# A change to a kernel

A Trainium2 kernel in raw Bass. Each change is traced through the code before it is run; then its result is given, and at the end why.

## The inputs

From the reference program:

~~~python
D_MODEL = 1024
BATCH = 1
SEQ = 256
DEPTH = 2
D_MIX = D_MODEL
CONV_CH = D_MIX // 4
CONV_WIDTH = 31
MLA_HEADS = 6
MLA_NOPE = 64
MLA_ROPE = 32
MLA_V = 64
MLA_Q_RANK = 256
MLA_KV_RANK = 128
DIFF_HEADS = 6
DIFF_HD = 32
DIFF_V = 2 * DIFF_HD
IN_COLS = 2 * CONV_CH + MLA_Q_RANK + MLA_KV_RANK + MLA_ROPE + 3 * DIFF_HEADS * DIFF_V
D_FF = 2816
N_EXPERTS = 8
TOP_K = 2
N_DENSE = (DEPTH + 1) // 2
N_MOE = DEPTH // 2
Q_BLOCK = 128
ROPE_THETA = 10000.0
RMS_EPS = 1e-6
LN_EPS = 1e-5
kernel_name = 'hybrid_conv_mla_diffattn_moe'
_drawn_inputs = setup_inputs
def setup_inputs(seed: int = 0) -> dict:
    key = jax.random.key(seed)
    ks = list(jax.random.split(key, 32))
    def nrm(shape, scale):
        return scale * jax.random.normal(ks.pop(), shape, jnp.float32)
    def gain(shape):
        return 1.0 + nrm(shape, 0.02)
    D, C, L = D_MODEL, CONV_CH, DEPTH
    return {
        'x': nrm((BATCH, SEQ, D), 1.0),
        'attn_norm': gain((L, D)),
        'w_in': nrm((L, D, IN_COLS), D ** -0.5),
        'b_glu': nrm((L, 2 * C), 0.02),
        'w_dw': nrm((L, CONV_WIDTH, C), CONV_WIDTH ** -0.5),
        'b_dw': nrm((L, C), 0.02),
        'conv_ln_g': gain((L, C)),
        'conv_ln_b': nrm((L, C), 0.02),
        'w_pw': nrm((L, C, C), C ** -0.5),
        'b_pw': nrm((L, C), 0.02),
        'q_norm': gain((L, MLA_Q_RANK)),
        'w_uq': nrm((L, MLA_Q_RANK, MLA_HEADS * (MLA_NOPE + MLA_ROPE)), MLA_Q_RANK ** -0.5),
        'kv_norm': gain((L, MLA_KV_RANK)),
        'w_ukv': nrm((L, MLA_KV_RANK, MLA_HEADS * (MLA_NOPE + MLA_V)), MLA_KV_RANK ** -0.5),
        'lambda_q1': nrm((L, DIFF_HD), 0.1),
        'lambda_k1': nrm((L, DIFF_HD), 0.1),
        'lambda_q2': nrm((L, DIFF_HD), 0.1),
        'lambda_k2': nrm((L, DIFF_HD), 0.1),
        'diff_subln': gain((L, DIFF_V)),
        'w_out': nrm((L, D_MIX, D), D_MIX ** -0.5),
        'ffn_norm': gain((L, D)),
        'w_gate_dense': nrm((N_DENSE, D, D_FF), D ** -0.5),
        'w_up_dense': nrm((N_DENSE, D, D_FF), D ** -0.5),
        'w_down_dense': nrm((N_DENSE, D_FF, D), D_FF ** -0.5),
        'w_router': nrm((N_MOE, D, N_EXPERTS), D ** -0.5),
        'w_gate_exp': nrm((N_MOE, N_EXPERTS, D, D_FF), D ** -0.5),
        'w_up_exp': nrm((N_MOE, N_EXPERTS, D, D_FF), D ** -0.5),
        'w_down_exp': nrm((N_MOE, N_EXPERTS, D_FF, D), D_FF ** -0.5),
        'final_norm': gain((D,)),
    }
def setup_inputs(seed=0):
    import zlib
    import numpy as np
    out = dict(_drawn_inputs(seed))
    spreads = {}
    factors = {'b_glu': 3.384,
     'conv_ln_g': 3.262,
     'conv_ln_b': 9.226,
     'q_norm': 8.0,
     'kv_norm': 7.732,
     'final_norm': 26.765,
     'b_pw': 6.217,
     'diff_subln': 4.838,
     'ffn_norm': 3.218}
    for name, (base, spread) in spreads.items():
        noise = np.random.default_rng([zlib.crc32(name.encode()), seed]).standard_normal(out[name].shape)
        drawn = base * np.exp(spread * noise) if base else spread * noise
        out[name] = __import__('jax').numpy.asarray(drawn.astype(out[name].dtype))
    for name, factor in factors.items():
        out[name] = (out[name] * factor).astype(out[name].dtype)
    return out
~~~

## The kernel

This version passes the check below. Parts that the changes do not touch are left out, as marked.

~~~python
import math
from contextlib import ExitStack
import numpy as np
import concourse.bass as bass
from concourse import mybir
ALU = mybir.AluOpType
ACT = mybir.ActivationFunctionType
AX = mybir.AxisListType
F32 = mybir.dt.float32
F32R = mybir.dt.float32r
I32 = mybir.dt.int32
U32 = mybir.dt.uint32
P = 128
D = 1024
T = 256
TT = T // P
KT = D // P
LAYERS = 2
# ... lines 19 to 26 left out
FF = 2816
NE = 8
# ... lines 29 to 38 left out
NIN = len(IN_PIECES)
NOUT = 4
FC = 256
NCH = FF // FC
NFF = 3 * NCH
PIECE = 2048
RAW_A, RAW_M, SPLIT = 4, 11, 3
NA = 2 * (NIN + NOUT) + NFF
DIRECT = (4, 5, 6, 7, 8)
NR = NA - LAYERS * len(DIRECT)
ITEMS_MAX = NE + 3
# ... lines 50 to 66 left out
CS_CENTRED = CS_TAPS + 1
CS_NORMED = CS_CENTRED + 1
CS = CS_NORMED + 3
# ... lines 70 to 75 stand in the diff
    order = [("G", 0), ("U", 0)]
    for c in range(1, NCH):
        order += [("G", c), ("U", c), ("D", c - 1)]
    return order + [("D", NCH - 1)]
ORDER = ff_order()
EW = 2 * FC
EC = (FF + EW - 1) // EW
def expert_width(c):
    return min(EW, FF - c * EW)
def expert_order():
    def up(kind, c):
        return [(kind, c, part) for part in range(expert_width(c) // FC)]
# ... lines 88 to 136 left out
def build(nc, a, out):
    with ExitStack() as ctx:
        region = [ctx]
        def sb(name, shape, dt=F32):
            return region[0].enter_context(nc.sbuf_tensor(name, shape, dt))
        def sem(name):
            return ctx.enter_context(nc.semaphore(name))
        bank = [ctx.enter_context(nc.psum_tensor(f"bank{i}", [P, 512], F32)) for i in range(8)]
# ... lines 145 to 158 left out
        half_neg = sb("half_neg", [P, 1])
# ... lines 160 to 162 left out
        upper_r = sb("upper_r", [P, P], F32R)
        ones_r = sb("ones_r", [P, P], F32R)
# ... lines 165 to 170 stand in the diff
        wq_nope = sb("wq_nope", [P, 2, HEADS, NOPE])
        wq_rope = sb("wq_rope", [P, 2, HEADS, ROPE])
# ... lines 173 to 178 left out
        dw_rows = sb("dw_rows", [LAYERS * TAPS, CONV])
        dw = sb("dw", [P, 2, LAYERS * TAPS])
        sub_g = sb("sub_g", [P, LAYERS])
        lam_in = sb("lam_in", [P, 4, LAYERS, HD])
# ... lines 183 to 187 left out
        region[0] = temps
# ... lines 189 to 214 left out
        region[0] = dense
# ... lines 216 to 221 left out
        dense.close()
        mixers.close()
        region[0] = ctx
        onehot = sb("onehot", [P, TT, P], F32R)
        onehot_t = sb("onehot_t", [P, TT, P], F32R)
        slot_i = sb("slot_i", [P, 1], U32)
# ... lines 228 to 235 stand in the diff
        idx = sb("idx", [P, TT, NE], U32)
        idf = sb("idf", [P, TT, NE])
        gap = sb("gap", [P, TT])
        e2 = sb("e2", [P, TT])
        w_top = sb("w_top", [P, 3, TT])
        oh = sb("oh", [P, 2, TT, NE])
# ... lines 242 to 250 left out
        rank = sb("rank", [P, NE])
        sel = sb("sel", [P, 3, NE])
        junk = sb("junk", [P, 15, NE])
        it_f = sb("it_f", [P, 4])
        it_i = sb("it_i", [P, 4], I32)
        pos_item = sb("pos_item", [P, TT, ITEMS_MAX + 1])
# ... lines 257 to 264 stand in the diff
        y_lo = hT_lo[:, 4:8, :].rearrange("p a b -> p (a b)")
        spare = xn[:].rearrange("p t d -> p (t d)")
# ... lines 267 to 269 left out
        xg = spare[:, 2 * EW:2 * EW + D]
# ... lines 271 to 291 left out
        piece_used = sem("piece_used")
# ... lines 293 to 305 left out
        mid_mm = sem("mid_mm")
# ... lines 307 to 333 left out
        x_upd = sem("x_upd")
# ... lines 335 to 352 left out
        yhi_done = sem("yhi_done")
        ylo_done = [sem(f"ylo_done{h}") for h in range(2)]
        scat_mm = [sem(f"scat_mm{q}") for q in range(4)]
# ... lines 356 to 360 left out
        rows_out = sem("rows_out")
        slot_mm = sem("slot_mm")
# ... lines 363 to 368 stand in the diff
        split_pieces = [n for n in range(NA) if n not in direct_pieces]
        def ring_no(n):
            return split_pieces.index(n) if n < NA else NR + n - NA
        def raw_slot(n):
            return raw_a[:, n % RAW_A, :], raw_in[n % RAW_A], 16 * (n // RAW_A + 1)
        trunk_uses = [len(range(s, NA, RAW_A)) if s < RAW_A else 0 for s in range(RAW_M)]
        def expert_slot(i, j):
            s = j % RAW_M
            tile = raw_a[:, s, :] if s < RAW_A else raw_m[:, s - RAW_A, :]
            return tile, raw_in[s], 16 * (trunk_uses[s] + j // RAW_M + 1) + i * (16 * NFF // RAW_M)
# ... lines 379 to 396 left out
        def expert_done(i, kind, c):
            return NA + E_ORDER.index((kind, c, expert_width(c) // FC - 1)) + 1 + i * NFF
# ... lines 399 to 410 left out
        def load_rows(eng, part):
# ... lines 412 to 418 left out
            for dst, src in moves[part]:
                eng.dma_start(dst, src).then_inc(early_in, 16)
        @block.sync
        def _(sp):
            for t in range(TT):
                sp.dma_start(x[:, t, :], a["x"][0, t * P:(t + 1) * P, :]).then_inc(x_in[t], 16)
            sp.dma_start(consts[:], a["table1"]).then_inc(early_in, 16)
            def load(n, src, view):
                if n >= RAW_A:
                    if n - RAW_A in direct_pieces:
                        sp.wait_ge(piece_used, n - RAW_A + 1)
                    else:
                        sp.wait_ge(lo_ready, ring_no(n - RAW_A) + 1)
                t, s, _ = raw_slot(n)
                sp.dma_start(view(t), src).then_inc(s, 16)
            def load_small(l):
                sp.dma_start(w_pw[:], a["w_pw"][l].rearrange("(k p) n -> p k n", p=P)).then_inc(small_in, 16)
                for c in range(2):
                    heads = a["w_uq"][l, c * P:(c + 1) * P, :].rearrange("p (h d) -> p h d", h=HEADS)
                    sp.dma_start(wq_nope[:, c], heads[:, :, 0:NOPE]).then_inc(small_in, 16)
                    sp.dma_start(wq_rope[:, c], heads[:, :, NOPE:QD]).then_inc(small_in, 16)
                heads = a["w_ukv"][l].rearrange("p (h d) -> p h d", h=HEADS)
                sp.dma_start(wk_nope[:], heads[:, :, 0:NOPE]).then_inc(small_in, 16)
                sp.dma_start(w_v[:], heads[:, :, NOPE:]).then_inc(small_in, 16)
            for l in range(LAYERS):
# ... lines 444 to 455 left out
                if l == 0:
                    sp.wait_ge(mid_mm, MID)
# ... lines 458 to 462 left out
            def expert_loads(e, i, first):
                for j, (kind, c, part) in enumerate(E_ORDER):
                    if first and j < RAW_A:
                        sp.wait_ge(lo_ready, ring_no(max(n for n in range(NA) if n % RAW_A == j)) + 1)
                    elif first and j < RAW_M:
                        sp.wait_ge(x_upd, 12)
                    else:
                        sp.wait_ge(lo_ready, NR + j - RAW_M + 1 + i * NFF)
                    t, s, _ = expert_slot(i, j)
                    one = bass.ds(e, 1)
                    if kind == "D":
                        f0 = c * EW + part * FC
                        src = a["w_down_exp"][0][one, f0:f0 + FC, :].rearrange("e (k p) n -> p (e k) n", p=P)
                    else:
                        w = a["w_gate_exp" if kind == "G" else "w_up_exp"][0]
                        rows = PIECE // expert_width(c) * P
# ... lines 479 to 485 stand in the diff
            n_items = sp.value_load(it_i[0:1, 0:1], min_val=NE, max_val=ITEMS_MAX)
            for j in range(3):
                e = sp.value_load(it_i[0:1, 1 + j:2 + j], min_val=0, max_val=NE - 1)
                with sp.If(n_items > NE + j):
                    expert_loads(e, NE + j, False)
            sp.wait_ge(xn_ready, TT * 2 * LAYERS + 1)
            sp.dma_start(out[0, 0:P, :], xn[:, 0, :]).then_inc(out_sent, 16)
            sp.wait_ge(out_sent, 16 * TT)
        @block.gpsimd
        def _(pool):
            nc.gpsimd.memset(ones[:], 1.0).then_inc(const_set, 1)
            nc.gpsimd.memset(half_neg[:], -0.5).then_inc(const_set, 1)
# ... lines 498 to 512 left out
            for m, name in enumerate(["lambda_q1", "lambda_k1", "lambda_q2", "lambda_k2"]):
                pool.dma_start(lam_in[:, m].rearrange("p l d -> p (l d)"),
                               a[name].rearrange("(o l) d -> o (l d)", o=1).broadcast_to([P, LAYERS * HD])
                               ).then_inc(params_in, 16)
            pool.dma_start(wr[:], a["w_router"][0].rearrange("(k p) e -> p k e", p=P)).then_inc(params_in, 16)
            for l in range(LAYERS):
                if l > 0:
                    norm_pow(2 * l)
                    pool.wait_ge(x_upd, 8)
                    zeros()
                pool.wait_ge(small_in, 16 * N_SMALL * (l + 1))
                half = ROPE // 2
# ... lines 525 to 530 stand in the diff
                norm_pow(2 * l + 1)
            pool.wait_ge(gfin_in, 16)
            pool.wait_ge(hT_mm, 16)
            for t in range(TT):
                nc.gpsimd.tensor_tensor(xn[:, t, :], xn[:, t, :], g_bc[:], ALU.mult).then_inc(h_rows, 1)
# ... lines 536 to 538 left out
            pool.dma_start(g_bc[:], a["final_norm"].rearrange("(o d) -> o d", o=1).broadcast_to([P, D])
                           ).then_inc(gfin_in, 16)
            def fetch(i, first=False):
                if not first:
                    pool.wait_ge(pad_done, i)
                pool.wait_ge(slot_ready, i + 1)
                nc.gpsimd.tensor_tensor(pool_pad[:], half_neg[:], half_neg[:], ALU.mult).then_inc(pad_done, 1)
                nc.gpsimd.indirect_dma_start(xg, None, rows_dram, bass.IndirectOffsetOnAxis(slot_i[:, 0:1], 0),
                                             bounds_check=T - 1, oob_is_err=False
                                             ).then_inc(xg_in, 16)
            pool.wait_ge(rows_out, 16 * TT)
            fetch(0, first=True)
            pool.wait_ge(items_ready, 1)
# ... lines 552 to 557 stand in the diff
        def head_of(k):
            return (k, k // 2) if k < HEADS else (2 * (5 - k // 2) + k % 2, 5 - k // 2)
        def hi_of(n):
# ... lines 561 to 564 left out
        def _(act):
            A = nc.scalar.activation
            def split(n):
# ... lines 568 to 570 left out
                if ring_no(n) >= SPLIT:
                    act.wait_ge(piece_used, split_pieces[ring_no(n) - SPLIT] + 1)
                A(hi_of(n)[:, 0:w], t[:, 0:w], ACT.Copy).then_inc(hi_ready, 1)
            def split_expert(i, j):
                t, s, v = expert_slot(i, j)
                act.wait_ge(s, v)
                act.wait_ge(piece_used, NA + j - SPLIT + 1 + i * NFF)
                A(hi_of(NA + j), t, ACT.Copy).then_inc(hi_ready, 1)
            def norm_squares(j, upd=None):
                for t in range(TT):
                    if upd is None:
                        act.wait_ge(x_in[t], 16)
                    else:
                        act.wait_ge(x_upd, upd + 2 * t + 2)
                    A(xn[:, t, :], x[:, t, :], ACT.Square, accum_out=ss[:, t:t + 1]).then_inc(sumsq, 1)
# ... lines 586 to 597 left out
            A(vecs[:], bank[4][:, 0:V_END], ACT.Copy).then_inc(setup_a, 1)
            act.wait_ge(setup_a, 1)
            for l in range(LAYERS):
# ... lines 601 to 610 left out
                if l == 0:
                    act.wait_ge(setup_t, 2)
                    A(dw[:], bank[7][:, 0:2 * LAYERS * TAPS].rearrange("p (c w) -> p c w", c=2),
                      ACT.Copy).then_inc(setup_a, 1)
# ... lines 615 to 618 left out
                def mid(g):
                    act.wait_ge(mid_mm, MID * l + g + 1)
                def mid_inc(ins):
                    ins.then_inc(mid_act, 1)
# ... lines 623 to 632 left out
                def copy_transposed(k):
# ... lines 634 to 636 left out
                    A(pt_sb[:, k % 2, :], bank[T_BANK[k % 2]][:, 0:3 * P], ACT.Copy).then_inc(pt_mla, 1)
# ... lines 638 to 642 left out
                for p in range(NIN):
# ... lines 644 to 666 left out
                    else:
                        src = b[:, 0:384].rearrange("p (t h d) -> p t h d", t=TT, h=3)
# ... lines 669 to 726 left out
                for k in range(SLOTS + 3):
# ... lines 728 to 747 left out
                    if k % 2 == 0 and 3 <= j < 6:
                        act.wait_ge(pv_mm, SLOTS * l + 2 * j + 2)
                        A(hT_hi[:, 2 + 5 - j, :], bank[O_BANK[j % 2]][:, 0:T], ACT.Copy).then_inc(cat_hi["mla"], 1)
# ... lines 751 to 786 left out
                if l == 0:
                    norm_evac(1, V_FFN)
                    for j, (kind, c) in enumerate(ORDER):
                        if j + 2 < NFF:
                            split(f0 + j + 2)
                        if kind == "G":
                            act.wait_ge(piece_used, dense_done("G", c))
                            for f in range(2):
                                A(d_g[:, f, :], bank[f][:, T:2 * T], ACT.Copy).then_inc(g_copied, 1)
                        if kind == "U":
                            act.wait_ge(piece_used, dense_done("U", c))
                            for f in range(2):
                                if c >= 1:
                                    act.wait_ge(prod_done, 2 * (c - 1) + f + 1)
                                A(d_u[:, f, :], bank[2 + f][:, T:2 * T], ACT.Copy).then_inc(u_copied, 1)
# ... lines 802 to 806 left out
                            for f in range(2):
                                act.wait_ge(prod_done, 2 * c + f + 1)
                                if c >= 2:
                                    act.wait_ge(piece_used, dense_done("D", c - 2))
                                A(d_hi[:, c % 2, f, :], d_prod[:, c % 2, f, :], ACT.Copy).then_inc(act_hi, 1)
# ... lines 812 to 814 left out
            A(lg_t[:], bank[4][0:2 * NE, 0:T], ACT.Copy).then_inc(logits_out, 1)
            for t in range(TT):
                act.wait_ge(h_rows, t + 1)
                A(ht_hi[:, t, :], xn[:, t, :], ACT.Copy).then_inc(ht_split, 1)
            act.wait_ge(route_v, RV_GAP)
            A(e2[:], gap[:], ACT.Exp).then_inc(route_a, 1)
            def first_gather_evac():
                for h in range(4):
                    act.wait_ge(gather_mm, h + 1)
                    part, b = (sel_hi, bank[6 + h]) if h < 2 else (sel_lo, bank[h - 2])
                    h0 = 4 * (h % 2)
                    A(part[:, h0:h0 + 4, :], b[:].rearrange("p (k s) -> p k s", k=4), ACT.Copy).then_inc(gathered, 1)
            def fetched_evac(i):
                for h in range(2):
                    act.wait_ge(gather_mm, 4 + 2 * i + h + 1)
# ... lines 830 to 835 stand in the diff
                    else:
                        with act.If(more):
                            split_expert(i, j + 2)
                    w = expert_width(c)
                    if kind == "G" and last_part(kind, c, part):
                        act.wait_ge(piece_used, expert_done(i, "G", c))
                        act.wait_ge(prod_done, GU0 + c + i * EC)
                        A(m_sg[:, 0:w], bank[0][:, 0:w], ACT.Silu).then_inc(sg_done, 1)
                    if kind == "U" and c == 2 and part == 0:
                        act.wait_ge(onehot_tmm, i + 1)
                        A(onehot_t[:], bank[6][:, 0:TT * P].rearrange("p (t s) -> p t s", t=TT),
                          ACT.Copy).then_inc(onehot_tdone, 1)
                    tc = transposed_after(kind, c, part)
                    if tc is not None:
                        act.wait_ge(act_t, tc + 1 + i * EC)
                        if tc >= 2:
                            act.wait_ge(piece_used, expert_done(i, "D", tc - 2))
                        nf = expert_width(tc) // P
                        A(m_hi[:, tc % 2, 0:nf, :], bank[2 + tc % 2][:, 0:nf * P].rearrange("p (f s) -> p f s", f=nf),
# ... lines 855 to 863 stand in the diff
            act.wait_ge(items_ready, 1)
# ... lines 865 to 871 stand in the diff
        def _(dve):
            V = nc.vector
            def split(n):
                w = trunk_width.get(n, PIECE)
                dve.wait_ge(hi_ready, ring_no(n) + 1)
                V.tensor_tensor(lo_of(n)[:, 0:w], raw_slot(n)[0][:, 0:w], hi_of(n)[:, 0:w].bitcast(F32),
                                ALU.subtract).then_inc(lo_ready, 1)
            def split_expert(i, j):
                dve.wait_ge(hi_ready, NR + j + 1 + i * NFF)
                V.tensor_tensor(lo_of(NA + j), expert_slot(i, j)[0], hi_of(NA + j).bitcast(F32),
                                ALU.subtract).then_inc(lo_ready, 1)
# ... lines 883 to 893 left out
            def update_and_norm(j, add):
                add(0)
                add(1)
                add(2)
                norm_ms(j, 0)
                add(3)
                norm_rows(j, 0)
                norm_ms(j, 1)
                norm_rows(j, 1)
            def norm_evac(j, g0):
                for k in range(KT):
                    dve.wait_ge(hThi_done, KT * j + 2 * (k // 2) + 2)
                    V.scalar_tensor_tensor(hT_lo[:, k, :], bank[k // 2][:, (k % 2) * T:(k % 2 + 1) * T],
                                           vecs[:, g0 + k:g0 + k + 1], hT_hi[:, k, :].bitcast(F32),
                                           ALU.mult, ALU.subtract).then_inc(hTlo_done, 1)
            def add_to_x(q, done, a, banks):
# ... lines 910 to 912 left out
                else:
                    dve.wait_ge(piece_used, done)
                V.tensor_tensor(x[:, t, n * 512:(n + 1) * 512], x[:, t, n * 512:(n + 1) * 512], banks[q][:],
                                ALU.add).then_inc(x_upd, 1)
# ... lines 917 to 922 left out
            V.tensor_scalar(neg_vecs[:], vecs[:], -1.0, None, ALU.mult).then_inc(setup_v, 1)
            for l in range(LAYERS):
# ... lines 925 to 929 left out
                def setup():
                    dve.wait_ge(params_in, 16 * N_PARAMS)
                    V.tensor_tensor(lam_prod[:], lam_in[:, 0:4:2], lam_in[:, 1:4:2], ALU.mult).then_inc(setup_v, 1)
                    dve.wait_ge(setup_v, 2)
                    V.tensor_reduce(lam_dot[:], lam_prod[:], AX.X, ALU.add).then_inc(setup_v, 1)
# ... lines 935 to 938 left out
                def setup_lambda():
# ... lines 940 to 942 left out
                    V.tensor_tensor(neg_lam[:], lam_exp[:, 1], lam_exp[:, 0], ALU.subtract).then_inc(setup_v, 1)
                    dve.wait_ge(setup_v, SETUP_V - LAYERS)
                    for m in range(LAYERS):
                        li = 0.8 - 0.6 * math.exp(-0.3 * m)
                        V.tensor_scalar(neg_lam[:, m:m + 1], neg_lam[:, m:m + 1], -li, None, ALU.add).then_inc(setup_v, 1)
# ... lines 948 to 1123 left out
                if l == 0:
                    norm_evac(1, V_FFN)
                    split(f0 + 1)
                    for j, (kind, c) in enumerate(ORDER):
# ... lines 1128 to 1134 left out
                        if kind == "U":
# ... lines 1136 to 1146 left out
                            for f in range(2):
                                dve.wait_ge(act_hi, 2 * c + f + 1)
                                V.tensor_tensor(d_lo[:, c % 2, f, :], d_prod[:, c % 2, f, :],
                                                d_hi[:, c % 2, f, :].bitcast(F32), ALU.subtract).then_inc(act_lo, 1)
# ... lines 1151 to 1159 left out
            def step(ins, wait=True):
                rv[0] += 1
                ins.then_inc(route_v, 1)
# ... lines 1163 to 1170 left out
            step(V.tensor_tensor(gap[:], m8[:, :, 1], m8[:, :, 0], ALU.subtract), wait=False)
# ... lines 1172 to 1182 left out
            step(V.tensor_scalar(less1[:], chosen[:].bitcast(F32), -1.0, None, ALU.add), wait=False)
            step(V.memset(pos_item[:], -1.0), wait=False)
# ... lines 1185 to 1209 left out
            step(V.tensor_tensor(g_item[:, :, 0:NE], gw[:, 0], gw[:, 1], ALU.add), wait=False)
            step(V.tensor_scalar(over[:], cnt[:], float(P), None, ALU.is_gt))
            step(V.tensor_tensor_scan(incl[:], ones[:, 0:NE], over[:], 0.0, ALU.mult, ALU.add))
            step(V.tensor_scalar(pos_hi[:], pos_item[:, :, 0:NE], -float(P), None, ALU.add), wait=False)
            step(V.tensor_tensor(rank[:], incl[:], over[:], ALU.subtract))
            for j in range(3):
                step(V.scalar_tensor_tensor(sel[:, j, :], rank[:], float(j), over[:], ALU.is_equal, ALU.mult),
                     wait=False)
            step(V.tensor_scalar(it_f[:, 0:1], incl[:, NE - 1:NE], float(NE), None, ALU.add))
            m = 0
            for j in range(3):
                for t in range(TT):
                    for src, dst in ((pos_hi, pos_item), (g_item, g_item)):
                        step(V.tensor_tensor_reduce(junk[:, m, :], sel[:, j, :], src[:, t, 0:NE], 1.0, 0.0, ALU.mult,
                                                    ALU.add, dst[:, t, NE + j:NE + j + 1]), wait=False)
                        m += 1
                step(V.tensor_tensor_reduce(junk[:, m, :], sel[:, j, :], iota[:, 0:NE], 1.0, 0.0, ALU.mult, ALU.add,
                                            it_f[:, 1 + j:2 + j]), wait=False)
# ... lines 1228 to 1237 stand in the diff
            def item(i, more, first=False):
                for j, (kind, c, part) in enumerate(E_ORDER):
                    if j + 2 < NFF or more is True:
                        split_expert(i, j + 2)
                    else:
                        with dve.If(more):
                            split_expert(i, j + 2)
                    w = expert_width(c)
                    if kind == "U" and last_part(kind, c, part):
                        dve.wait_ge(sg_done, GU0 + c + 1 + i * EC)
                        dve.wait_ge(piece_used, expert_done(i, "U", c))
                        dve.wait_ge(act_t, c + i * EC)
                        V.tensor_tensor(m_prod[:, 0:w], bank[1][:, 0:w], m_sg[:, 0:w], ALU.mult).then_inc(prod_done, 1)
                    tc = transposed_after(kind, c, part)
                    if tc is not None:
                        nf = expert_width(tc) // P
                        dve.wait_ge(act_hi, GU0 + tc + 1 + i * EC)
                        V.tensor_tensor(m_lo[:, tc % 2, 0:nf, :],
                                        bank[2 + tc % 2][:, 0:nf * P].rearrange("p (f s) -> p f s", f=nf),
                                        m_hi[:, tc % 2, 0:nf, :].bitcast(F32), ALU.subtract).then_inc(act_lo, 1)
                    if tc == EC - 1:
                        for h in range(2):
                            dve.wait_ge(gathered, 4 + 2 * i + h + 1)
                            V.tensor_tensor(sel_lo[:, 4 * h:4 * h + 4, :],
# ... lines 1262 to 1273 stand in the diff
                        make_onehot(i + 1)
                        dve.wait_ge(route_v, rv[0] + 1 + i)
# ... lines 1276 to 1291 stand in the diff
            def mm3(o, lh, ll, rh, rl, start, stop):
                M(o, lh, rh, start=start, stop=False)
# ... lines 1294 to 1307 left out
            for l in range(LAYERS):
# ... lines 1309 to 1323 left out
                def project(p):
# ... lines 1325 to 1357 left out
                    r.then_inc(piece_used, 1)
# ... lines 1359 to 1488 left out
                for k in range(SLOTS + 1):
# ... lines 1490 to 1513 left out
                    if k == 5:
# ... lines 1515 to 1517 left out
                        r.then_inc(mid_mm, 1)
# ... lines 1519 to 1521 left out
                if l == 0:
                    f0 = n0 + NIN + NOUT
                    for j, (kind, c) in enumerate(ORDER):
# ... lines 1525 to 1527 left out
                        if kind == "D":
# ... lines 1529 to 1540 left out
                            r.then_inc(piece_used, 1)
                        else:
                            if c >= 1:
                                pe.wait_ge(g_summed if kind == "G" else u_summed, 2 * c)
# ... lines 1545 to 1554 left out
                            r.then_inc(piece_used, 1)
# ... lines 1556 to 1573 left out
            def first_gather():
                pe.wait_ge(onehot_done, 3)
                for src, b0, parts_done in ((ht_hi, 6, ht_split), (ht_lo, 0, ht_lo_done)):
                    pe.wait_ge(parts_done, TT)
                    for h in range(2):
                        for kk in range(4):
                            k = 4 * h + kk
                            for t in range(TT):
                                r = M(bank[b0 + h][:, kk * P:(kk + 1) * P], src[:, t, k * P:(k + 1) * P],
# ... lines 1583 to 1589 left out
            def fetched_transposes(i):
                pe.wait_ge(xg_in, 16 * (i + 1))
                for h in range(2):
                    for kk in range(4):
# ... lines 1594 to 1605 stand in the diff
                  ).then_inc(scat_mm[q], 1)
            def transpose_act(i, c):
                pe.wait_ge(prod_done, GU0 + c + 1 + i * EC)
                pe.wait_ge(act_lo, GU0 + c - 1 + i * EC)
# ... lines 1610 to 1612 left out
            def item(i, first=False):
                for j, (kind, c, part) in enumerate(E_ORDER):
                    pe.wait_ge(lo_ready, NR + j + 1 + i * NFF)
                    w = expert_width(c)
                    wh, wl = expert_view(hi_of(NA + j), kind, c), expert_view(lo_of(NA + j), kind, c)
                    if kind == "D":
                        if c == EC - 2 and part == 1:
                            transpose_act(i, EC - 1)
# ... lines 1621 to 1626 stand in the diff
                                r = mm3(bank[4 + n][:], m_hi[:, c % 2, ff, :], m_lo[:, c % 2, ff, :],
                                        wh[:, f, n * 512:(n + 1) * 512], wl[:, f, n * 512:(n + 1) * 512],
                                        c == 0 and ff == 0, c == EC - 1 and f == 1)
                    else:
                        if part == 0 and c >= 1:
                            if kind == "G":
                                pe.wait_ge(sg_done, GU0 + c + i * EC)
                            else:
                                pe.wait_ge(prod_done, GU0 + c + i * EC)
                        o = bank[0 if kind == "G" else 1][:, 0:w]
                        for kk in range(PIECE // w):
                            k = part * (PIECE // w) + kk
                            if kind == "G" and c == 0 and k % 4 == 0:
                                if first:
                                    pe.wait_ge(gathered, 3 + k // 4)
                                else:
                                    pe.wait_ge(gathered_lo, k // 4 - 1 + 2 * i)
                            r = mm3(o, sel_hi[:, k, :], sel_lo[:, k, :], wh[:, kk, :], wl[:, kk, :],
                                    k == 0, k == KT - 1)
# ... lines 1646 to 1658 stand in the diff
            first_gather()
            item(0, first=True)
            pe.wait_ge(items_ready, 1)
            n_items = pe.value_load(it_i[0:1, 0:1], min_val=NE, max_val=ITEMS_MAX)
# ... lines 1663 to 1669 stand in the diff
def kernel(**inputs):
    import concourse.bacc as bacc
    from concourse.bass_utils import run_bass_kernel_spmd as run
# ... lines 1673 to 1675 left out
    a = {name: nc.dram_tensor(f"in_{name}", v.shape, F32, kind="ExternalInput").ap() for name, v in arrays.items()}
    out = nc.dram_tensor("out", (1, T, D), F32, kind="ExternalOutput").ap()
    build(nc, a, out)
    r = run(nc, [{f"in_{name}": v for name, v in arrays.items()}], core_ids=[0])
    return r.results[0]["out"]
~~~

## The check

Each version is built for the chip and then run in the instruction-level simulator with its race detector on. The run must end, and the outputs must be finite and agree with the reference within bounds. A version can fail by a data race, a semaphore race, a deadlock, NaN or inf, wrong values, a read of memory that it has not written, or a refusal by the build. The simulator fills memory that was never written with NaN and refuses most reads of bytes that still belong to an earlier tile.

## Change 1, to the kernel above

~~~diff
--- before.py
+++ after.py
@@ -70,6 +70,8 @@
 RV_GAP, RV_CHOSEN = 5, 13
 GU0 = 2 * NCH
 XU0 = 12
+Y_OUT = 17
+N_CODES = 19
 CR = 3 * HEADS
 SETUP_V = 5 + 2 * LAYERS
 def ff_order():
@@ -165,6 +167,7 @@
         wr_parts = sb("wr_parts", [P, KT, 2, NE], F32R)
         tok_r = sb("tok_r", [P, TT, 2], F32R)
         rows_dram = nc.dram_tensor("rows_dram", (T, D), F32, kind="Internal").ap()
+        y_dram = nc.dram_tensor("y_dram", (ITEMS_MAX * P, D), F32, kind="Internal").ap()
         mixers = ExitStack()
         region[0] = mixers
         w_pw = sb("w_pw", [P, 2, CONV])
@@ -228,8 +231,6 @@
         pool_pad = sb("pool_pad", [P, 1])
         g_bc = sb("g_bc", [P, D])
         raw_m = sb("raw_m", [P, RAW_M - RAW_A, PIECE])
-        ht_hi = sb("ht_hi", [P, TT, D], F32R)
-        ht_lo = sb("ht_lo", [P, TT, D], F32R)
         lg_t = sb("lg_t", [2 * NE, T])
         lg = sb("lg", [P, TT, NE])
         m8 = sb("m8", [P, TT, NE])
@@ -257,8 +258,26 @@
         g_item = sb("g_item", [P, TT, ITEMS_MAX + 1])
         p_col = sb("p_col", [P, TT])
         g_col = sb("g_col", [P, TT])
+        c_junk = sb("c_junk", [P, 8, NE])
+        c_pos = sb("c_pos", [P, TT, 2])
+        c_rank = sb("c_rank", [P, TT, 2])
+        c_over = sb("c_over", [P, TT, 2])
+        c_row = sb("c_row", [P, TT, 2])
+        c_keep = sb("c_keep", [P, TT, 2])
+        c_gate = sb("c_gate", [P, TT, 2])
+        c_end = sb("c_end", [P, 1])
+        slot_pad = sb("slot_pad", [P, 1])
+        c_idx = sb("c_idx", [P, TT * 2], U32)
         m_hi = sb("m_hi", [P, 2, 4, P], F32R)
         m_lo = sb("m_lo", [P, 2, 4, P], F32R)
+        rows_split = ExitStack()
+        region[0] = rows_split
+        ht_hi = sb("ht_hi", [P, TT, D], F32R)
+        ht_lo = sb("ht_lo", [P, TT, D], F32R)
+        rows_split.close()
+        region[0] = ctx
+        y_f = sb("y_f", [P, D])
+        y_rows = sb("y_rows", [P, 3, D])
         sel_hi = hT_hi[:, 0:4, :].rearrange("p a b -> p (a b)").rearrange("p (k s) -> p k s", k=KT)
         sel_lo = hT_lo[:, 0:4, :].rearrange("p a b -> p (a b)").rearrange("p (k s) -> p k s", k=KT)
         y_hi = hT_hi[:, 4:8, :].rearrange("p a b -> p (a b)")
@@ -363,6 +382,13 @@
         slot_ready = sem("slot_ready")
         xg_in = sem("xg_in")
         pad_done = sem("pad_done")
+        yf_done = sem("yf_done")
+        y_sent = sem("y_sent")
+        y_init = sem("y_init")
+        codes = sem("codes")
+        y_rows_in = sem("y_rows_in")
+        x_rows = sem("x_rows")
+        y_scaled = sem("y_scaled")
         gathered_lo = sem("gathered_lo")
         block = ctx.enter_context(nc.Block())
         direct_pieces = {LAYER_PIECE0[l] + p for l in range(LAYERS) for p in DIRECT}
@@ -479,7 +505,12 @@
                         src = w[one, part * rows:(part + 1) * rows, c * EW:c * EW + expert_width(c)
                                 ].rearrange("e (k p) n -> p (e k) n", p=P)
                     sp.dma_start(expert_view(t, kind, c), src).then_inc(s, 16)
+                    if not first and j == Y_OUT:
+                        sp.wait_ge(yf_done, 2 * i)
+                        sp.dma_start(y_dram.rearrange("(i p) d -> i p d", p=P)[bass.ds(i - 1, 1), :, :]
+                                     .rearrange("o p d -> p (o d)"), y_f[:]).then_inc(y_sent, 16)
             expert_loads(0, 0, True)
+            sp.wait_ge(y_init, 16)
             with sp.Fori(1, NE) as i:
                 expert_loads(i, i, False)
             sp.wait_ge(items_ready, 1)
@@ -525,6 +556,10 @@
                 for m in range(2):
                     nc.gpsimd.tensor_copy(wq_swap[:, :, :, m * half:(m + 1) * half],
                                           wq_rope[:, :, :, (1 - m) * half:(2 - m) * half]).then_inc(w_swapped, 1)
+                if l == 0:
+                    pool.wait_ge(mid_mm, 9)
+                    pool.dma_start(y_dram[(NE - 1) * P:ITEMS_MAX * P, :], a["w_out"][0][0:(ITEMS_MAX - NE + 1) * P, :]
+                                   ).then_inc(y_init, 16)
                 if l == LAYERS - 1:
                     pool.wait_ge(mid_mm, MID * l + 6)
                     pool.dma_start(g_bc[:], a["ffn_norm"][l:l + 1, :].broadcast_to([P, D])).then_inc(gfin_in, 16)
@@ -552,6 +587,33 @@
             n_items = pool.value_load(it_i[0:1, 0:1], min_val=NE, max_val=ITEMS_MAX)
             with pool.Fori(1, n_items) as i:
                 fetch(i)
+            pool.wait_ge(codes, N_CODES)
+            pool.wait_ge(y_sent, n_items * 16)
+            pool.wait_ge(pad_done, n_items)
+            nc.gpsimd.tensor_tensor(pool_pad[:], half_neg[:], half_neg[:], ALU.mult).then_inc(pad_done, 1)
+            def fetch_rows(n):
+                c = TT * (n % 2) + n // 2
+                if n >= 3:
+                    pool.wait_ge(x_rows, n - 2)
+                nc.gpsimd.indirect_dma_start(y_rows[:, n % 3, :], None, y_dram,
+                                             bass.IndirectOffsetOnAxis(c_idx[:, c:c + 1], 0),
+                                             bounds_check=ITEMS_MAX * P - 1, oob_is_err=False
+                                             ).then_inc(y_rows_in, 16)
+            def add_rows(n):
+                t, m = n % 2, n // 2
+                pool.wait_ge(y_rows_in, 16 * (n + 1))
+                nc.gpsimd.tensor_scalar(y_rows[:, n % 3, :], y_rows[:, n % 3, :], c_gate[:, t, m:m + 1], None, ALU.mult
+                                        ).then_inc(y_scaled, 1)
+                pool.wait_ge(y_scaled, n + 1)
+                if n >= 2:
+                    pool.wait_ge(x_rows, n - 1)
+                nc.gpsimd.tensor_tensor(x[:, t, :], x[:, t, :], y_rows[:, n % 3, :], ALU.add).then_inc(x_rows, 1)
+            for n in range(3):
+                fetch_rows(n)
+            add_rows(0)
+            fetch_rows(3)
+            for n in range(1, 4):
+                add_rows(n)
             norm_pow(2 * LAYERS)
         def units_of(k):
             return [2 * k, 2 * k + 1] if k < HEADS else [HEADS + k]
@@ -830,6 +892,11 @@
                     A(sel_hi[:, 4 * h:4 * h + 4, :], bank[6 + h][:].rearrange("p (k s) -> p k s", k=4),
                       ACT.Copy).then_inc(gathered, 1)
             def item(i, more):
+                if more is not True:
+                    act.wait_ge(piece_used, NA + i * NFF)
+                    act.wait_ge(y_sent, i * 16)
+                    for h in range(2):
+                        A(y_f[:, h * 512:(h + 1) * 512], bank[4 + h][:], ACT.Copy).then_inc(yf_done, 1)
                 for j, (kind, c, part) in enumerate(E_ORDER):
                     if j + 2 < NFF or more is True:
                         split_expert(i, j + 2)
@@ -855,9 +922,7 @@
                           ACT.Copy).then_inc(act_hi, 1)
                     if tc == EC - 1:
                         fetched_evac(i)
-                act.wait_ge(piece_used, expert_done(i, "D", EC - 1))
-                for h in range(2):
-                    A(y_hi[:, h * 512:(h + 1) * 512], bank[4 + h][:], ACT.Copy).then_inc(yhi_done, 1)
+            A(slot_pad[:], half_neg[:], ACT.Copy).then_inc(y_sent, 16)
             first_gather_evac()
             act.wait_ge(rows_out, 16 * TT)
             item(0, True)
@@ -865,7 +930,10 @@
             n_items = act.value_load(it_i[0:1, 0:1], min_val=NE, max_val=ITEMS_MAX)
             with act.Fori(1, n_items) as i:
                 item(i, i < n_items - 1)
-            norm_squares(2 * LAYERS, n_items * 4 + (XU0 - 4))
+            act.wait_ge(piece_used, n_items * NFF + NA)
+            for h in range(2):
+                A(y_hi[:, h * 512:(h + 1) * 512], bank[4 + h][:], ACT.Copy).then_inc(yhi_done, 1)
+            norm_squares(2 * LAYERS, XU0)
             act.wait_ge(xn_ready, TT * (2 * LAYERS + 1))
             act.dma_start(out[0, P:2 * P, :], xn[:, 1, :]).then_inc(out_sent, 16)
         @block.vector
@@ -1228,10 +1296,44 @@
                 m += 1
             dve.wait_ge(route_v, rv[0])
             V.tensor_copy(it_i[:], it_f[:]).then_inc(items_ready, 1)
-            def scatter_add(items, q):
+            cd = [0]
+            def code(ins):
+                cd[0] += 1
+                ins.then_inc(codes, 1)
+            def code_step(n):
+                if n < 8:
+                    t, m, ranks = n // 2 % 2, n % 2, n >= 4
+                    src, dst = (rank[:], c_rank) if ranks else (pos_item[:, t, 0:NE], c_pos)
+                    return code(V.tensor_tensor_reduce(c_junk[:, n, :], oh[:, m, t, :], src, 1.0, 0.0, ALU.mult, ALU.add,
+                                                       dst[:, t, m:m + 1]))
+                dve.wait_ge(codes, cd[0])
+                chosen_e = idf[:, :, 0:2]
+                if n == 8:
+                    code(V.tensor_scalar(c_over[:], c_pos[:], float(P), None, ALU.is_ge))
+                elif n == 9:
+                    code(V.tensor_tensor(c_rank[:], c_rank[:], chosen_e, ALU.subtract))
+                elif n == 10:
+                    code(V.tensor_scalar(c_rank[:], c_rank[:], float(NE - 1), float(P), ALU.add, ALU.mult))
+                elif n == 11:
+                    code(V.tensor_tensor(c_rank[:], c_rank[:], c_over[:], ALU.mult))
+                elif n == 12:
+                    code(V.scalar_tensor_tensor(c_row[:], chosen_e, float(P), c_pos[:], ALU.mult, ALU.add))
+                elif n == 13:
+                    code(V.tensor_tensor(c_row[:], c_row[:], c_rank[:], ALU.add))
+                elif n == 14:
+                    code(V.tensor_scalar(c_end[:], it_f[:, 0:1], -1.0, float(P), ALU.add, ALU.mult))
+                elif n == 15:
+                    code(V.tensor_scalar(c_keep[:], c_row[:], c_end[:, 0:1], None, ALU.is_lt))
+                elif n == 16:
+                    code(V.tensor_tensor(c_row[:], c_row[:], c_keep[:], ALU.mult))
+                elif n == 17:
+                    code(V.tensor_copy(c_idx[:], c_row[:].rearrange("p t m -> p (t m)")))
+                elif n == 18:
+                    code(V.tensor_tensor(c_gate[:], c_keep[:], w_top[:, 0:2, :].rearrange("p m t -> p t m"), ALU.mult))
+            def scatter_add(q):
                 t, n = q // 2, q % 2
-                dve.wait_ge(scat_mm[q], items)
-                dve.wait_ge(x_upd, XU0 - 7 + q + 4 * items)
+                dve.wait_ge(scat_mm[q], 1)
+                dve.wait_ge(x_rows, TT * 2)
                 xs = x[:, t, n * 512:(n + 1) * 512]
                 V.scalar_tensor_tensor(xs, bank[6 + q % 2][:], g_col[:, t:t + 1], xs, ALU.mult, ALU.add
                                        ).then_inc(x_upd, 1)
@@ -1262,12 +1364,10 @@
                                             bank[6 + h][:].rearrange("p (k s) -> p k s", k=4),
                                             sel_hi[:, 4 * h:4 * h + 4, :].bitcast(F32), ALU.subtract
                                             ).then_inc(gathered_lo, 1)
-                    if not first and c <= 1 and kind == ("U", "G")[c] and part == 0:
-                        scatter_add(i, 2 * c)
-                        scatter_add(i, 2 * c + 1)
+                    if first and 2 <= j < 2 + N_CODES:
+                        code_step(j - 2)
                     if kind == "D" and c == 2 and part == 0:
                         dve.wait_ge(onehot_tmm, i + 1)
-                        dve.wait_ge(x_upd, XU0 + 4 * i)
                         V.tensor_copy(g_col[:], g_item[:, :, bass.ds(i, 1)].rearrange("p t o -> p (t o)")
                                       ).then_inc(route_v, 1)
                         dve.wait_ge(onehot_done, 3 + 3 * i)
@@ -1276,16 +1376,16 @@
                     if kind == "U" and c == 4 and part == 0:
                         dve.wait_ge(slot_mm, i + 1)
                         V.tensor_copy(slot_i[:], bank[7][:, 0:1]).then_inc(slot_ready, 1)
-                for h in range(2):
-                    dve.wait_ge(yhi_done, 2 * i + 1 + h)
-                    V.tensor_tensor(y_lo[:, h * 512:(h + 1) * 512], bank[4 + h][:],
-                                    y_hi[:, h * 512:(h + 1) * 512].bitcast(F32), ALU.subtract).then_inc(ylo_done[h], 1)
             item(0, True, first=True)
             n_items = dve.value_load(it_i[0:1, 0:1], min_val=NE, max_val=ITEMS_MAX)
             with dve.Fori(1, n_items) as i:
                 item(i, i < n_items - 1)
+            for h in range(2):
+                dve.wait_ge(yhi_done, 1 + h)
+                V.tensor_tensor(y_lo[:, h * 512:(h + 1) * 512], bank[4 + h][:],
+                                y_hi[:, h * 512:(h + 1) * 512].bitcast(F32), ALU.subtract).then_inc(ylo_done[h], 1)
             dve.wait_ge(gfin_in, 32)
-            update_and_norm(2 * LAYERS, lambda q: scatter_add(n_items, q))
+            update_and_norm(2 * LAYERS, scatter_add)
         @block.tensor
         def _(pe):
             M = nc.tensor.matmul
@@ -1594,12 +1694,12 @@
                         k = 4 * h + kk
                         r = nc.tensor.transpose(bank[6 + h][:, kk * P:(kk + 1) * P], xg[:, k * P:(k + 1) * P], ident)
                     r.then_inc(gather_mm, 1)
-            def scatter(items, q):
+            def scatter(q):
                 t, n = q // 2, q % 2
                 if q < 2:
-                    pe.wait_ge(ylo_done[n], items)
+                    pe.wait_ge(ylo_done[n], 1)
                 else:
-                    pe.wait_ge(x_upd, XU0 + q - 5 + 4 * items)
+                    pe.wait_ge(x_upd, XU0 + q - 1)
                 b = bank[6 + q % 2]
                 M(b[:], onehot_t[:, t, :], y_hi[:, n * 512:(n + 1) * 512], start=True, stop=False)
                 M(b[:], onehot_t[:, t, :], y_lo[:, n * 512:(n + 1) * 512], start=False, stop=True
@@ -1621,6 +1721,8 @@
                             pe.wait_ge(onehot_tdone, i + 1)
                             fetched_transposes(i)
                         pe.wait_ge(act_lo, GU0 + c + 1 + i * EC)
+                        if not first and c == 0 and part == 0:
+                            pe.wait_ge(yf_done, i * 2)
                         for f in range(2):
                             for n in range(2):
                                 ff = 2 * part + f
@@ -1646,13 +1748,9 @@
                     r.then_inc(piece_used, 1)
                     if kind == "G" and c >= 1 and last_part(kind, c, part):
                         transpose_act(i, c - 1)
-                    if not first and c <= 1 and kind == ("U", "G")[c] and part == 0:
-                        scatter(i, 2 * c)
-                        scatter(i, 2 * c + 1)
                     if kind == "G" and c == 4 and part == 0:
                         slots_of(i)
                     if kind == "U" and c == 2 and part == 0:
-                        pe.wait_ge(x_upd, XU0 + 4 * i)
                         for t in range(TT):
                             r = nc.tensor.transpose(bank[6][:, t * P:(t + 1) * P], onehot[:, t, :].bitcast(F32), ident)
                         r.then_inc(onehot_tmm, 1)
@@ -1663,7 +1761,7 @@
             with pe.Fori(1, n_items) as i:
                 item(i)
             for q in range(4):
-                scatter(n_items, q)
+                scatter(q)
 _INS = ["x", "attn_norm", "w_in", "b_glu", "w_dw", "b_dw", "conv_ln_g", "conv_ln_b", "w_pw", "b_pw", "q_norm", "w_uq",
         "kv_norm", "w_ukv", "lambda_q1", "lambda_k1", "lambda_q2", "lambda_k2", "diff_subln", "w_out", "ffn_norm",
         "w_gate_dense", "w_up_dense", "w_down_dense", "w_router", "w_gate_exp", "w_up_exp", "w_down_exp", "final_norm"]
~~~

### Trace

1. Hunks in order.
- Constants `Y_OUT = 17`, `N_CODES = 19`.
- DRAM buffer `y_dram` of 11*128 rows.
- `ht_hi`, `ht_lo` move after `m_lo` into `rows_split`, which closes. `y_f` and `y_rows` follow. `c_*` and `slot_pad` are added.
- Seven new semaphores.
- SP stores `y_f` at j == 17 and waits `y_init` once.
- Pool initialises the `y_dram` tail, then fetches rows, scales them and adds them into `x`.
- ACT copies banks 4 and 5 to `y_f` at the start of items 1 and up, pads `y_sent`, and writes `y_hi` only at the end.
- DVE runs 19 `code_step`s in item 0, and `scatter_add` moves to the end.
- PE waits `yf_done`, and scatters only the last item.

2. Space and aliasing. `ht_hi` and `ht_lo` take 8 + 8 KiB. `y_f` takes 4 KiB and `y_rows` 12 KiB, the same 16 KiB. The other growth is a few hundred bytes, and the total cannot be formed. Can `y_f` be written while PE still reads `ht_hi`? ACT's first write follows `act.wait_ge(piece_used, NA + i * NFF)` with i = 1, so `first_gather()` is over. `y_rows` is written after `y_sent`, later still.

3. `y_dram` coverage. SP writes blocks i-1 for i = 1..n_items-1, so blocks 0..6 at least. The init covers rows 896..1407 from `w_out[0][0:512]`, 512 rows on each side. For n_items = 11, block 9 is rewritten, and `sp.wait_ge(y_init, 16)` orders that after the init. No unwritten row remains.

4. Pool's `pool.wait_ge(mid_mm, 9)` in layer 0 needs MID to be at least 9. MID stands in omitted lines. The old code waits on `MID * l + 6`, so no contradiction is visible.

5. The y store cycle. The ACT pad gives `y_sent` 16. At i = 1 ACT waits 16, copies twice, and `yf_done` is 2. SP at j == 17 waits 2 and sends, giving 32. At i = 2 ACT waits 32, so `y_f` is free. At i = n_items-1 the last DMA brings n_items*16, which is Pool's wait. Could the cycle lock? SP at j = 17 of item i needs splits only through j = 6 or 7 of that item; PE reaches those before D c = 0 or waits only for `yf_done, i * 2`, which ACT supplies at the item's start. No cycle appears. Only one store is in flight at a time.

6. The pad itself is an ACT instruction with `then_inc(y_sent, 16)` on a semaphore that DMAs use next. The Trainium skill's DMA page says a DMA semaphore should be dedicated and be 0 at first DMA use, and its main page says compute semaphores go by 1. Here it is 16 at the first store. Whether the builder enforces this is not shown, so it stays a secondary risk. The count itself is consistent.

7. Banks 4 and 5. PE restarts them at D c = 0 after `pe.wait_ge(yf_done, i * 2)`, and the last item is read after `piece_used, n_items * NFF + NA`. Ordered.

8. Removed `x_upd` waits. PE's `onehot` transpose writes bank 6. Its last readers before that are the sel evacuations, and PE has already waited `gathered_lo` up to 2*i at G c = 0, k = 4, or `gathered` in item 0. `g_col` is both written and read by DVE; its final value is item n_items-1, matching the last `onehot_t`. The write is followed by `dve.wait_ge(route_v, rv[0] + 1 + i)`.

9. Codes. j = 2..20 gives n = 0..18, so `codes` ends at 19. Steps 0..7 read finished `rank`, `pos_item` and `oh`; later steps wait `cd[0]`. Row arithmetic: e*128 + pos, plus over*(rank - e + 7)*128. For pos = 130, e = 3, rank = 0 that is 384 + 130 + 512 = 1026 = 8*128 + 2. This matches overflow item NE+0, slot 2. `c_end` is (n_items-1)*128, so last-item rows get index 0 and gate 0. Row 0 is finite.

10. Index layout. `c_idx` columns are 2t+m. Pool's `c = TT * (n % 2) + n // 2` gives 0, 2, 1, 3 for (t, m) = (0,0), (1,0), (0,1), (1,1). `c_gate[:, t, m:m + 1]` agrees. What `w_top[:, 0:2]` holds is in omitted lines.

11. `y_rows` slots. Fetches 0, 1, 2 go to slots 0, 1, 2 and fetch 3 goes to slot 0 after `x_rows` 1, which add 0 gives. The scaling is fenced by `y_scaled`. Adds 2 and 3 wait `x_rows` 1 and 2, so the read-modify-write of `x` is ordered.

12. `y_rows_in` itself. `for n in range(3): fetch_rows(n)` issues three indirect DMAs with no wait between them, all `.then_inc(y_rows_in, 16)`. Then `add_rows(0)` executes `pool.wait_ge(y_rows_in, 16 * (n + 1))`, that is 16, while up to 48 can arrive. Is 16 proof that DMA 0 landed? By the Trainium skill's DMA page, on this software path all 16 engines post +1 separately, DMAs are not ordered across engines, and a shared semaphore lets a later DMA's early completions fill an earlier one's count. For example 12 from DMA 0 and 4 from DMA 1 reach 16 with four shares of slot 0 missing.

13. Could another line close it? `y_sent`, `codes` and `pad_done` all precede the three issues. `x_rows` only holds fetch 3. `add_rows(1)` waits 32 with DMAs 2 and 3 possibly in flight, and `add_rows(2)` waits 48 beside DMA 3. Only the wait for 64 is a full total. The comparable loads differ: `x_in[t]` is one per transfer, and `rows_out` is awaited at 16*TT. The ambiguity stands open.

14. Tail. `scatter_add` waits `x_rows` 4 and `scat_mm[q]` 1. PE q = 2 waits `x_upd` 13 and q = 3 waits 14, freeing banks 6 and 7. `norm_squares` waits 14 and 16. The counts close and no deadlock is seen.

15. Weighing. The arithmetic, aliasing and loop counts hold. The open fault is `y_rows_in`: waits for 16, 32 and 48 that increments of different in-flight DMAs can meet, with the read of `y_rows` as the consequence. The detector should meet it as a semaphore race at `add_rows(0)`. Behind it rank the non-zero `y_sent` at first DMA use and the unseen MID. The version could still pass if the detector treats one Pool queue's DMAs as completing in order. The forecast is a semaphore race.

Verdict before the run: it fails with a semaphore race (chance of passing: 36 in 100).

### Result

The version failed with a semaphore race.

~~~text
SemaphoreRace: Pool (I-1103) waits for semaphore $206 y_rows_in >= 16, which can be met by Pool (I-1095) (incremented it to 16) and also by Pool (I-1101) (incremented it to 48): on hardware the wait may pass after either.
~~~

## Trying a fix

Steps 12 and 13 found this fault. Pool (I-1095) is the indirect DMA of `fetch_rows(0)`, I-1101 that of `fetch_rows(2)`, and I-1103 the wait of `add_rows(0)` for `y_rows_in` >= 16. This repair gives each slot of `y_rows` its own count, so that the three fetches can stay in flight together.

~~~diff
--- before.py
+++ after.py
@@ -387,5 +387,5 @@
         y_init = sem("y_init")
         codes = sem("codes")
-        y_rows_in = sem("y_rows_in")
+        y_rows_in = [sem(f"y_rows_in{s}") for s in range(3)]
         x_rows = sem("x_rows")
         y_scaled = sem("y_scaled")
@@ -599,8 +599,8 @@
                                              bass.IndirectOffsetOnAxis(c_idx[:, c:c + 1], 0),
                                              bounds_check=ITEMS_MAX * P - 1, oob_is_err=False
-                                             ).then_inc(y_rows_in, 16)
+                                             ).then_inc(y_rows_in[n % 3], 16)
             def add_rows(n):
                 t, m = n % 2, n // 2
-                pool.wait_ge(y_rows_in, 16 * (n + 1))
+                pool.wait_ge(y_rows_in[n % 3], 16 * (n // 3 + 1))
                 nc.gpsimd.tensor_scalar(y_rows[:, n % 3, :], y_rows[:, n % 3, :], c_gate[:, t, m:m + 1], None, ALU.mult
                                         ).then_inc(y_scaled, 1)
~~~

Slots 1 and 2 receive one DMA each and are awaited at 16. Slot 0 receives fetches 0 and 3, and fetch 3 is issued only after `add_rows(0)` has waited for 16, so its increment follows that wait and 32 is a full total. Two more semaphores are needed; the printed number $206 suggests room below 256. What remains is a fault behind this one, such as the ACT pad on `y_sent` or a wrong value in the combine. None shows in the printed lines. Chance of passing: 77 in 100.

The patched version passed the check.

The run confirms that one semaphore for each slot of `y_rows` removes the race and that the outputs agree with the reference; the patched version was not run on a chip. The patch cures the fault: the first three fetches still overlap, and no order is added. It gives up two more semaphores and no part of the change. The three edits only work together.

## Why change 1 failed

On this software path each of the 16 engines of a DMA posts its own +1, and nothing orders DMAs across engines, so when two DMAs in flight share one semaphore, the later one can fill the earlier one's count. The rule comes from the Trainium skill's DMA page. Before the change there were no row fetches to combine: `scatter_add` added each item into `x` from PSUM.

A chip would be harmed: by that page the scaling could read `y_rows` partitions that have not landed and give wrong sums (not run).

The trace in hindsight. The forecast was right. Steps 12 and 13 decided it, and both hold. Recounted: `y_sent` ends at n_items*16, codes number 19, the overflow example gives row 1026, the index columns run 0, 2, 1, 3, and the tail waits are 13 and 14 on PE, 14 and 16 on ACT. Step 4 rested on the left-out value of MID, and step 10 left `w_top` open. The patched version keeps both and passes the check, which settles them for the simulator. Step 6's secondary risk, the ACT increment of `y_sent` by 16 before its first DMA, also stands unchanged in the patched version: the checker accepts it, but that says nothing about the chip.

To carry over. When a change prefetches several DMAs into rotating slots, compare each wait's value with the count that the semaphore can reach from all increments that are ordered neither after the wait nor after the increments that it counts. If a wait is below that count, it does not prove that its own slot has landed, even when one queue issues all the DMAs.
